# A change to a kernel

A Trainium2 kernel in Tile. Each change is traced through the code before it is run; then its result is given, and at the end why.

## The inputs

From the reference program:

~~~python
D_MODEL = 2048
BATCH = 1
SEQ = 256
DEPTH = 1
DEC_BATCH = 8
DEC_SEQ = 4
PAST_LEN = 2048
PAGE_SIZE = 128
D_MIX = D_MODEL
CONV_CH = D_MIX // 2
HGRN_WIDTH = D_MIX - CONV_CH
CONV_WIDTH = 31
HGRN_HEAD_K = 128
HGRN_HEAD_V = 128
HGRN_HEADS = HGRN_WIDTH // HGRN_HEAD_K
HGRN_CHUNK = 64
N_GROUPS = 4
EXPERTS_PER_GROUP = 8
N_EXPERTS = N_GROUPS * EXPERTS_PER_GROUP
TOP_K_IN_GROUP = 2
D_EXPERT = D_MODEL // 4
EPS = 1e-6
IN_COLS = 2 * CONV_CH + 2 * HGRN_HEADS * HGRN_HEAD_K + 2 * HGRN_HEADS * HGRN_HEAD_V
kernel_name = "hybrid_conformerconv_hgrn2_hmoe_step"
_drawn_inputs = setup_inputs
def setup_inputs(seed: int = 0) -> dict:
    key = jax.random.key(seed)
    ks = jax.random.split(key, 24)
    def nrm(k, shape, scale):
        return jax.random.normal(k, shape, jnp.float32) * scale
    return {
        'x_prompt': nrm(ks[0], (BATCH, SEQ, D_MODEL), 1.0),
        'x_sample': nrm(ks[1], (DEC_BATCH, DEC_SEQ, D_MODEL), 1.0),
        'state_conv': nrm(ks[2], (DEPTH, DEC_BATCH, CONV_WIDTH - 1, CONV_CH), 0.5),
        'state_hgrn': nrm(ks[3], (DEPTH, DEC_BATCH, HGRN_HEADS, HGRN_HEAD_K, HGRN_HEAD_V), 0.1),
        'norm_mix': 1.0 + nrm(ks[4], (DEPTH, D_MODEL), 0.02),
        'w_in': nrm(ks[5], (DEPTH, D_MODEL, IN_COLS), D_MODEL ** -0.5),
        'w_dw': nrm(ks[6], (DEPTH, CONV_WIDTH, CONV_CH), CONV_WIDTH ** -0.5),
        'b_dw': nrm(ks[7], (DEPTH, CONV_CH), 0.02),
        'ln_conv_g': 1.0 + nrm(ks[8], (DEPTH, CONV_CH), 0.02),
        'ln_conv_b': nrm(ks[9], (DEPTH, CONV_CH), 0.02),
        'lb_logits': nrm(ks[10], (DEPTH + 1, HGRN_HEADS * HGRN_HEAD_K), 0.5),
        'hgrn_norm_g': 1.0 + nrm(ks[11], (DEPTH, HGRN_HEAD_V), 0.02),
        'w_out': nrm(ks[12], (DEPTH, D_MIX, D_MODEL), D_MIX ** -0.5),
        'norm_ffn': 1.0 + nrm(ks[13], (DEPTH, D_MODEL), 0.02),
        'w_router_group': nrm(ks[14], (DEPTH, D_MODEL, N_GROUPS), D_MODEL ** -0.5),
        'b_router_group': nrm(ks[15], (DEPTH, N_GROUPS), 0.01),
        'w_router_expert': nrm(ks[16], (DEPTH, D_MODEL, N_EXPERTS), D_MODEL ** -0.5),
        'b_router_expert': nrm(ks[17], (DEPTH, N_EXPERTS), 0.01),
        'w_exp_gate': nrm(ks[18], (DEPTH, N_EXPERTS, D_MODEL, D_EXPERT), D_MODEL ** -0.5),
        'w_exp_up': nrm(ks[19], (DEPTH, N_EXPERTS, D_MODEL, D_EXPERT), D_MODEL ** -0.5),
        'w_exp_down': nrm(ks[20], (DEPTH, N_EXPERTS, D_EXPERT, D_MODEL), D_EXPERT ** -0.5),
        'norm_final': 1.0 + nrm(ks[21], (D_MODEL,), 0.02),
    }
def setup_inputs(seed=0):
    import zlib
    import numpy as np
    out = dict(_drawn_inputs(seed))
    spreads = {}
    factors = {'hgrn_norm_g': 13.645,
     'b_router_group': 200.0,
     'b_router_expert': 15.128,
     'norm_final': 20.909,
     'b_dw': 3.614,
     'ln_conv_g': 11.065,
     'ln_conv_b': 5.492,
     'norm_ffn': 4.046}
    for name, (base, spread) in spreads.items():
        noise = np.random.default_rng([zlib.crc32(name.encode()), seed]).standard_normal(out[name].shape)
        drawn = base * np.exp(spread * noise) if base else spread * noise
        out[name] = __import__('jax').numpy.asarray(drawn.astype(out[name].dtype))
    for name, factor in factors.items():
        out[name] = (out[name] * factor).astype(out[name].dtype)
    return out
~~~

## The kernel

This version passes the check below. Parts that the changes do not touch are left out, as marked.

~~~python
from contextlib import ExitStack, nullcontext
import numpy as np
import concourse.bass as bass
import concourse.tile as tile
from concourse import mybir
from concourse._compat import with_exitstack
F32 = mybir.dt.float32
F32R = mybir.dt.float32r
BF16 = mybir.dt.bfloat16
I32 = mybir.dt.int32
AF = mybir.ActivationFunctionType
ALU = mybir.AluOpType
AX = mybir.AxisListType
PSUM = bass.MemoryType.PSUM
D = 2048
KT = 16
NP = 256
NS = 32
N = NP + NS
TT = 96
NT = 3
CW = 31
NE = 32
# ... lines 24 to 42 left out
VB = 2
# ... lines 44 to 49 left out
KORD = list(range(8, 16)) + list(range(8))
EPS = 1e-6
LNEXP = "natural_log_exp_and_others"
def constants():
# ... lines 54 to 79 left out
    for i, d in enumerate((f, g)):
        o = 0
        for k, v in d.items():
# ... lines 83 to 87 left out
    m = [np.tile(x[:, (p // h) % 2 == 1], (1, 2)) for x, h in zip(m, (1, 2, 4, 8, 16))] + small
# ... lines 89 to 97 left out
def trunk_step(ctx: ExitStack, tc: tile.TileContext, a, o):
    nc = tc.nc
    V, S, G, T = nc.vector, nc.scalar, nc.gpsimd, nc.tensor
    const = ctx.enter_context(tc.tile_pool(name="const", bufs=1))
    S.preload_act_table_set(LNEXP)
    ident = const.tile([128, 128], F32, name="ident")
    S.dma_start(out=ident, in_=a["id"])
    def C(name):
        i, lo, hi = COFF[name]
        return (cr if i else cf)[:, lo:hi]
# ... lines 108 to 113 left out
    wr = const.tile([128, KT * 36 + 28], F32, name="wr")
# ... lines 115 to 118 left out
    e64 = const.tile([TT, NE], BF16, name="e64")
# ... lines 120 to 122 left out
    psz = ctx.enter_context(tc.tile_pool(name="psz", bufs=1, space=PSUM))
    ps_stack = [ExitStack()]
    ps_now = {}
    def banks(**tags):
# ... lines 127 to 129 left out
        ps_now.update(tags, pool=ps_stack[0].enter_context(tc.tile_pool(name="psb", bufs=1, space=PSUM)))
    def bank(tag):
        if tag == "z":
            return psz.tile([128, 512], F32, name=tag, tag=tag, bufs=2)
        return ps_now["pool"].tile([128, 512], F32, name=tag, tag=tag, bufs=ps_now[tag])
    banks(**PS0)
    NSLOT = {"raw": 3, "hi": 2, "lo": 2}
    slots = ctx.enter_context(tc.tile_pool(name="slots", bufs=1))
    def wslot(tag, dt=F32):
        if tag[0] == "x":
            return xsl.tile([128, 2048], F32, name=tag, tag=tag, bufs=XA if tag == "xa" else XB)
        return slots.tile([128, 2048], dt, name=tag, tag=tag, bufs=NSLOT[tag])
    def lnexp():
        return tc.issue_after(S.preload_act_table_set(LNEXP).ins)
    def rsqrt(dst, src, scale, t, n):
        m, y = t[:, 0], t[:, 1]
        V.tensor_scalar(m, src, scale, EPS, op0=ALU.mult, op1=ALU.add)
        S.activation(y, src, AF.Ln, scale=scale, bias=eps[:n])
        S.activation(y, y, AF.Exp, scale=-0.5)
        y2 = t[:, 2]
        V.tensor_mul(y2, y, y)
        V.scalar_tensor_tensor(m, y2, -0.5, m, op0=ALU.mult, op1=ALU.mult)
        V.scalar_tensor_tensor(dst, m, 1.5, y, op0=ALU.add, op1=ALU.mult)
    early, loads = [], []
    def load_cols(src, c):
        w = wslot("raw").rearrange("p (k c) -> p k c", c=128)
        loads.append(nc.sync.dma_start(out=w, in_=src[:, :, c * 128:(c + 1) * 128]).ins)
        return w
    def project(src, c, xh, xl, xf=None, tag="z"):
        w = early.pop(0) if early else load_cols(src, c)
        if xf is not None:
            ps = bank("z")
# ... lines 162 to 167 stand in the diff
            while x_end:
                order.enter_context(tc.issue_after(x_end.pop().ins))
# ... lines 170 to 184 stand in the diff
            if lane and lane[0][2]():
                try:
                    next(lane[0][1])
                except StopIteration:
                    lane.pop(0)
    def finish(upto=None):
        while any(upto in (None, name) for lane in lanes.values() for name, _, _ in lane):
            advance()
    cl = ctx.enter_context(tc.tile_pool(name="cl", bufs=1))
    def half(pool, name, tag, dt=F32):
        return pool.tile([128, 8, N], dt, name=name, tag=tag)
    def cols(*hs):
        return [h[:, k] for h in hs for k in range(8)]
# ... lines 198 to 200 left out
    c1 = s1.enter_context(tc.tile_pool(name="c1", bufs=1))
# ... lines 202 to 208 left out
    hp = s1.enter_context(tc.tile_pool(name="hp", bufs=1))
    hlo = cols(half(hp, "hla", "l0", F32R), half(hp, "hlb", "l1", F32R))
    hT = cols(half(hp, "ha", "c0"), half(hp, "hb", "c1"))
    xs = ExitStack()
    xp = xs.enter_context(tc.tile_pool(name="xp", bufs=1))
    xt = xp.tile([TT, NT, D], F32, name="xt")
    x0, x1 = a["x_prompt"][0], a["x_sample"].rearrange("b t d -> (b t) d")
    def load_x(h):
        cs = slice(h * 1024, (h + 1) * 1024)
        for t in range(2):
            nc.sync.dma_start(out=xt[:, t, cs], in_=x0[t * TT:(t + 1) * TT, cs])
        nc.sync.dma_start(out=xt[0:64, 2, cs], in_=x0[192:256, cs])
        nc.sync.dma_start(out=xt[64:96, 2, cs], in_=x1[:, cs])
# ... lines 222 to 231 left out
    early += [load_cols(w_in, c) for c in FIRST]
# ... lines 233 to 235 left out
    pb = bank("gsm")
    par_t = T.transpose(pb[:, :NPAR], prow, ident[:NPAR, :NPAR])
    V.tensor_copy(par, pb[:, :NPAR])
    nmix, bdw, lng, lnb, lbl, nffn, hng = (par[:, 0:16], par[:, 16:24], par[:, 24:32], par[:, 32:40],
# ... lines 240 to 245 left out
    def xpose(k, copy):
        pb = bank("tp")
        for t in range(NT):
            T.transpose(pb[:, t * TT:(t + 1) * TT], xt[:, t, k * 128:(k + 1) * 128], ident[:TT, :TT])
        copy(xT[k], pb[:, :N])
    for h in range(2):
        for t in range(NT):
            xv = xt[:, t, h * 1024:(h + 1) * 1024]
            if t < 2:
                S.activation(junk, xv, AF.Square, accum_out=ssq[:, t, h:h + 1])
            else:
                V.scalar_tensor_tensor(junk2, xv, 1.0, xv, op0=ALU.mult, op1=ALU.mult, accum_out=ssq[:, t, h:h + 1])
        if h == 0:
            for k in range(8):
                xpose(k, S.copy if k % 4 == 3 else V.tensor_copy)
    V.reduce_sum(rstd, ssq, axis=AX.X)
    rsqrt(rstd, rstd, 1.0 / D, rt, TT)
    pb = bank("tp")
    for t in range(NT):
        T.transpose(pb[:, t * TT:(t + 1) * TT], rstd[:, t:t + 1].to_broadcast([TT, 128]), ident[:TT, :TT])
    rb = xp.tile([128, N], F32, name="rb")
    V.tensor_copy(rb, pb[:, :N])
    with tc.issue_after(par_t.ins):
        for k in range(8, KT):
            xpose(k, S.copy)
    for k in range(KT):
        V.scalar_tensor_tensor(hT[k], xT[k], nmix[:, k:k + 1], rb, op0=ALU.mult, op1=ALU.mult)
        x_end = [S.copy(hhi[k], hT[k])]
# ... lines 274 to 279 stand in the diff
    S.copy(wdw.rearrange("p j w -> p (j w)"), pb[:, :8 * CW])
    lt = xp.tile([128, 4, 8], F32, name="lt")
    V.tensor_max(lt[:, 0], lbl[:, 0:8], lbl[:, 8:16])
    V.tensor_sub(lt[:, 1], lbl[:, 0:8], lt[:, 0])
    V.tensor_sub(lt[:, 2], lbl[:, 8:16], lt[:, 0])
    S.activation(lt[:, 1:3], lt[:, 1:3], AF.Exp)
    V.tensor_add(lt[:, 3], lt[:, 1], lt[:, 2])
    V.reciprocal(lt[:, 3], lt[:, 3])
    V.tensor_mul(lbc, lt[:, 1], lt[:, 3])
    V.tensor_scalar(oml, lbc, -1.0, 1.0, op0=ALU.mult, op1=ALU.add)
    V.tensor_scalar(nom, oml, -1.0, None, op0=ALU.mult)
# ... lines 291 to 293 left out
    wk = wk_stack.enter_context(tc.tile_pool(name="wk", bufs=1))
    def W(shape, name, bufs=2, dt=F32):
        return wk.tile(shape, dt, name=name, tag=name, bufs=bufs)
    xlg = const.tile([128, N], F32, name="xlg")
    def logits(ps, x, c):
        u = 64 * (c % 2)
        T.matmul(ps[u:u + 64, :N], wr[:, c * 36:c * 36 + 64], x, start=c < 2, stop=c >= KT - 2)
    def router_rows():
        V.memset(wr[:, KT * 36:], 0.0)
        wr3 = wr[:, :KT * 36].rearrange("p (k e) -> p k e", e=36)
        nc.sync.dma_start(out=wr3[:, :, 0:4], in_=a["w_router_group"][0].rearrange("(k p) e -> p k e", p=128))
# ... lines 305 to 311 stand in the diff
                    in_=a["state_conv"][0, :, 4:30].rearrange("b w c -> b (w c)"))
    def x_logits(_):
        router_rows()
        ps = bank("tp")
        for c in range(KT):
            logits(ps, xT[c], c)
        S.copy(xlg, ps[:, :N])
    stv = a["state_conv"][0].rearrange("(g b) w c -> (b w) g c", g=2)
    nz = [0]
    def zcol(c):
        nz[0] += 1
        return project(w_in, c, hhi, hlo, hT if nz[0] <= 2 else None)
    conv_in = {}
    npd = [0, None]
    def conv_z(j):
        stc = W([120, 2, 128], "stc")
        G.dma_start(out=stc, in_=stv[:, :, j * 128:(j + 1) * 128])
        ps = zcol(8 + j)
        sg = W([128, N], "sg")
        with tc.high_priority():
            S.activation(sg, ps, AF.Sigmoid)
        ps = zcol(j)
# ... lines 334 to 336 left out
        us = W([128, NS], "us")
        with tc.high_priority():
            V.tensor_mul(ep[:, 30:], ps[:, :NP], sg[:, :NP])
            V.tensor_mul(us, ps[:, NP:], sg[:, NP:])
        S.copy(es[:, :, 30:34], us.rearrange("p (b t) -> p b t", t=4))
        tp = bank("tp")
        for g in range(2):
            T.transpose(tp[:, g * 120:(g + 1) * 120], stc[:, g], ident[:120, :120])
        S.copy(es[:, :, 0:30], tp[:, :240].rearrange("p (b w) -> p b w", w=30))
        tp = bank("tp")
        T.transpose(tp[:30, 0:128], ep[:, NP:NP + 30], ident)
        T.matmul(tp[32:64, 0:128], us, ident, start=True, stop=True)
        uc = W([64, 128], "uc", 1)
        S.copy(uc[:30], tp[:30, 0:128])
        S.copy(uc[32:64], tp[32:64, 0:128])
# ... lines 352 to 354 left out
    def conv_taps(j):
        ep, es = conv_in.pop(j)
        if j == 0:
            catc.append(half(hp, "catc", "c0"))
        cr = catc[0][:, j]
        tot = None
        for w0 in range(0, CW - NSTT, 4):
            pd = cl.tile([128, 2, 4, NP], F32, name="pd", tag=f"t{npd[0] // 2 % 2}") if npd[0] % 2 == 0 else npd[1]
            npd[1] = pd
            pg = pd[:, npd[0] % 2]
            npd[0] += 1
            for i in range(4):
                w = w0 + i
                S.activation(pg[:, i], ep[:, w:w + NP], AF.Identity, scale=wdw[:, j, w:w + 1],
                             bias=bdw[:, j:j + 1] if w == 0 else 0.0)
            if tot is None:
# ... lines 371 to 376 left out
        for w in range(CW - NSTT, CW):
            V.scalar_tensor_tensor(cr[:, :NP], ep[:, w:w + NP], wdw[:, j, w:w + 1], cr[:, :NP],
                                   op0=ALU.mult, op1=ALU.add)
        for u in range(2):
            pr = W([128, 496], "pr", 1).rearrange("p (t b w) -> p t b w", t=2, b=8)
            for t in range(2):
                V.tensor_mul(pr[:, t], es[:, :, 2 * u + t:2 * u + t + CW],
                             wdw[:, j, None, :].to_broadcast([128, 8, CW]))
            V.reduce_sum(cr[:, NP:].rearrange("p (b t) -> p t b", t=4)[:, 2 * u:2 * u + 2], pr, axis=AX.X)
        V.tensor_scalar(cr[:, NP:], cr[:, NP:], bdw[:, j:j + 1], None, op0=ALU.add)
    catc, cath, parts_hl = [], [], []
    def split(src, j, hi, lo):
        S.copy(hi[:, j], src[:, j])
        V.tensor_sub(lo[:, j], src[:, j], hi[:, j].bitcast(F32))
    def mean(x):
        ps = bank("tp")
# ... lines 393 to 397 left out
        ps = bank("tp")
        T.matmul(ps[:, :N], C("s4").to_broadcast([128, 128]), m4, start=True, stop=True)
        return ps
    def norm_mean(_):
        craw = catc[0]
        pm = mean(lambda j: craw[:, j])
        for j in range(8):
            V.tensor_sub(craw[:, j], craw[:, j], pm[:, :N])
            sqs.append(W([128, N], "sqc", 4))
            ins = S.activation(sqs[j], craw[:, j], AF.Square)
        sqs.append(ins)
    def norm_var(_):
        sqi = sqs.pop()
# ... lines 411 to 419 left out
        S.activation(x, x, AF.Silu, scale=lng[:, j:j + 1], bias=lnb[:, j:j + 1])
# ... lines 421 to 427 left out
        ps = zcol(40 + j)
# ... lines 429 to 434 left out
    def gated(j):
        gt = grp.pop(("gt", j))
        rs = grp["rs", j // 4]
        hh = j % 4
# ... lines 439 to 458 left out
        ps = zcol(24 + j)
# ... lines 460 to 463 left out
        S.activation(fg, sg, AF.Identity, scale=oml[:, j:j + 1], bias=lbc[:, j:j + 1])
        k = W([128, N], "k")
        S.activation(k, sg, AF.Identity, scale=nom[:, j:j + 1], bias=oml[:, j:j + 1])
# ... lines 467 to 471 left out
        ps = zcol(16 + j)
# ... lines 473 to 479 left out
        ps = zcol(32 + j)
# ... lines 481 to 493 left out
    def attend(j):
        k, q, qf, v, fg, td = parts.pop(j)
        hh = j % 4
# ... lines 497 to 502 left out
        att = W([128, 3, 128], "att")
# ... lines 504 to 511 left out
        def grow(k, qf, h):
            m = N if h < 4 else NP
            n = m // (2 * h)
            k2, q2 = W([128, N], "kv", VB), W([128, N], "qv", VB)
# ... lines 516 to 533 left out
        k1, qf1 = grow(k, qf, 1)
# ... lines 535 to 539 left out
        k2, qf2 = grow(k1, qf1, 2)
# ... lines 541 to 580 left out
        tp = bank("tp").rearrange("p (a b) -> p a b", b=128)
# ... lines 582 to 611 left out
    def sample(gi):
# ... lines 613 to 615 left out
        att = W([128, 32], "atts", 1)
# ... lines 617 to 640 left out
    def pair_state(p, up=None):
        gps, qes = grp["ps"], grp["q"]
        hs = (2 * p, 2 * p + 1)
# ... lines 644 to 650 left out
        for b in range(8):
            for h in hs:
                hh = h % 4
# ... lines 654 to 657 left out
        for h in hs:
            V.tensor_mul(s0[h], s0[h], dec[:, h, :, None].to_broadcast([128, 8, 128]))
            for u in range(2):
                pn = bank("att")
# ... lines 662 to 672 left out
    def sample_out(gi, tok, att4):
# ... lines 674 to 679 left out
        S.copy(cath[0][:, gi * 4:gi * 4 + 4, NP:], po[:, 0:128].rearrange("p (h t) -> p h t", t=32))
        sq = W([128, 128], "sqs", 1)
        sqi = S.activation(sq, po[:, 0:128], AF.Square)
        T.matmul(gps[:, 488:489], sq, on128[:, 0:1], start=True, stop=True)
        grp["ms", gi] = gps
        grp["msi", gi] = sqi
    late = []
    def later(f, urge=False):
        def run(j):
            with tc.high_priority() if urge else nullcontext():
# ... lines 690 to 696 left out
    for step in ("h0 H0 c0 h1 H1 x t0 c1 h2 H2 t1 c2 h3 H3 t2 c3 s0 R0 h4 H4 t3 c4 h5 H5 p2 t4 c5 c6 h6 H6 t5 c7 t6 h7 H7 t7 R1 g0 a0 g1 a1 m v g2 a2 g3 a3 f0 f1 f2 f3 f4 f5 f6 f7 g4 g5 a4 a5 g6 g7 a6 a7").split():
        kind, j = step[0], int(step[1:] or 0)
        if kind in beside:
            lane = "a" if kind == "a" else "m" if kind in "mvf" else "H"
            ready = (lambda j=j: ("rs", j // 4) in grp) if kind == "a" else lambda: True
            lanes[lane].append((step, beside[kind](j), ready))
# ... lines 703 to 711 left out
    sm = ctx.enter_context(tc.tile_pool(name="sm", bufs=1))
    acc = sm.tile([TT, NT, D], F32, name="acc")
    xsl = ctx.enter_context(tc.tile_pool(name="xs", bufs=1))
    p2 = ExitStack()
    w2 = p2.enter_context(tc.tile_pool(name="w2", bufs=1))
    chi, clo = cols(chc, parts_hl[0]), cols(clc, parts_hl[1])
    for t in range(2):
        nc.sync.dma_start(out=acc[:, t], in_=x0[t * TT:(t + 1) * TT])
    nc.sync.dma_start(out=acc[0:64, 2], in_=x0[192:256])
    nc.sync.dma_start(out=acc[64:96, 2], in_=x1)
    ssq2 = sm.tile([TT, NT, KT], F32, name="ssq2")
    w_out = a["w_out"][0].rearrange("(k p) c -> p k c", p=128)
    prl = bank("o")
# ... lines 725 to 736 left out
    npm = sm.tile([128, KT], F32, name="npm")
    nc.sync.dma_start(out=npm.rearrange("p (q i) -> p q i", i=4),
                      in_=a["norm_ffn"].rearrange("l (q p i) -> p (l q) i", p=128, i=4))
    def wlast(es, q, cuts):
        ws = [xslot().rearrange("p (k c) -> p k c", c=512) for _ in es]
        for i in range(cuts):
            ks = slice(i * 4 // cuts, (i + 1) * 4 // cuts)
            for w, e in zip(ws, es):
                src = wlv[bass.ds(e, 1), q, :, ks].rearrange("e p k c -> (e p) k c")
                nc.sync.dma_start(out=w[:, ks], in_=src)
# ... lines 747 to 751 left out
            return ahead.pop((which, who(e), q))
        view = (wgv, wuv, wdv[:, q // 2])[which]
        i = q % 2 if which == 2 else q
        w = xslot(over).rearrange("p (k c) -> p k c", c=1024 if which == 2 else 512)
        src = view[e, i] if isinstance(e, int) else view[bass.ds(e, 1), i].rearrange("e p k c -> (e p) k c")
        queue.dma_start(out=w, in_=src)
        return w
    ltok, ldec = late
# ... lines 760 to 766 stand in the diff
                              in_=a["state_hgrn"][0, :, 4 + hh].rearrange("b d v -> d b v"))
    def late_scale():
        for hh in range(4):
            V.tensor_mul(ls0[hh // 2][:, hh % 2], ls0[hh // 2][:, hh % 2],
# ... lines 771 to 798 stand in the diff
            which, q, e = i // 2 % 2, i // 4, i % 2
        else:
            n = len(es)
# ... lines 802 to 812 stand in the diff
        tp = bank("tp").rearrange("p (a b) -> p a b", b=128)
# ... lines 814 to 831 stand in the diff
        if c == LATE + 5:
            with tc.issue_after(vi.ins):
                late_scale()
# ... lines 835 to 845 stand in the diff
        return w2.tile(shape, dt, name=name)
    def b3(x, n):
        return x[:, :, None].to_broadcast([TT, NT, n])
    rs2 = sv([TT, NT], "rs2")
    rt2 = sv([TT, 3, NT], "rt2")
    V.reduce_sum(rs2, ssq2, axis=AX.X)
    with ahead_ln:
        rsqrt(rs2, rs2, 1.0 / D, rt2, TT)
    lg = sv([TT, NT, 36], "lg")
    V.tensor_add(xlg, xlg, prl[:, :N])
    tp = bank("tp")
    for t in range(NT):
        sel = T.matmul(tp[:TT, t * 36:(t + 1) * 36], xlg[:, t * TT:(t + 1) * TT], C("sel"), start=True, stop=True)
    for t in range(NT):
        V.scalar_tensor_tensor(lg[:, t], tp[:TT, t * 36:(t + 1) * 36], rs2[:, t:t + 1], rbias,
                               op0=ALU.mult, op1=ALU.add)
# ... lines 862 to 873 stand in the diff
    V.reduce_max(gm, gl, axis=AX.X)
    ohg = sv([TT, NT, 4], "ohg")
    V.tensor_tensor(ohg, gl, b3(gm, 4), op=ALU.is_equal)
    V.scalar_tensor_tensor(ohg, ohg, -1000.0, iot[:, None, :4].to_broadcast([TT, NT, 4]), op0=ALU.mult, op1=ALU.add)
    gf = tv([TT, NT], "gf")
    V.tensor_reduce(gf, ohg, axis=AX.X, op=ALU.min)
    V.tensor_tensor(ohg, ohg, b3(gf, 4), op=ALU.is_equal)
# ... lines 881 to 883 left out
    el = sv([TT, NT, 8], "el")
    V.reduce_sum(el, eg, axis=AX.X)
# ... lines 886 to 890 left out
    V.scalar_tensor_tensor(bf1, df1, 0.0, C("tri8")[:TT, None, :].to_broadcast([TT, NT, 64]),
                           op0=ALU.is_equal, op1=ALU.mult)
    V.scalar_tensor_tensor(bf1, df1, 0.0, bf1, op0=ALU.is_gt, op1=ALU.add)
    od = sv([TT, NT, 8], "od")
    V.reduce_sum(od, bf, axis=AX.X)
    def b4(x):
        return x.to_broadcast([TT, NT, 4, 8])
    pk = sv([TT, 3, NT, 8], "pk")
    V.tensor_scalar(pk[:, 2], od, 1.5, None, op0=ALU.is_lt)
    mb = tv([TT, NT, NE], "mb", BF16)
    V.tensor_mul(mb.rearrange("p t (g e) -> p t g e", e=8), b4(pk[:, 2, :, None, :]), b4(ohg[:, :, :, None]))
    nm = tv([TT, NT, 2], "nm")
    V.tensor_scalar(nm, mb[:, :, 0:2], -float(EXB), float(EXB), op0=ALU.mult, op1=ALU.add)
    pr, pn = bank("o"), bank("tp")
    for t in range(NT):
        T.matmul(pr[:TT, t * NE:(t + 1) * NE], onb, e64, start=True, stop=False)
        for u in range(t):
            T.matmul(pr[:TT, t * NE:(t + 1) * NE], onb, mb[:, u], start=False, stop=False)
# ... lines 909 to 914 stand in the diff
    key = sv([TT, 2, NT], "key")
    rows = sv([128, 4, N], "rows")
    xei = sv([1, 2 * XPAIRS + 1], "xei", I32)
    eid = sv([1, NE - NST], "eid", I32)
    def weights():
        ge = sv([TT, NT, 4], "ge")
        V.tensor_sub(ge, gl, b3(gm, 4))
        S.activation(ge, ge, AF.Exp)
        v1, v2 = sv([TT, NT], "v1"), sv([TT, NT], "v2")
        V.reduce_max(v1, el, axis=AX.X)
        V.tensor_mul(od, pk[:, 1], el)
        V.reduce_sum(v2, od, axis=AX.X)
        pt = sv([TT, NT], "pt")
        V.reduce_sum(pt, ge, axis=AX.X)
        V.reciprocal(pt, pt)
        wts = sv([TT, 2, NT], "wts")
        dd = sv([TT, NT], "dd")
# ... lines 932 to 938 left out
    def slot_rows(wts):
        for i, src in enumerate((key[:, 0], key[:, 1], wts[:, 0], wts[:, 1])):
            pb = bank("z")
            for t in range(NT):
                in_turn(T.transpose, pb[:, t * TT:(t + 1) * TT], src[:, t:t + 1].to_broadcast([TT, 128]), ident[:TT, :TT])
            nc.any.tensor_copy(rows[:, i], pb[:, :N])
    p2.close()
    ek = ctx.enter_context(tc.tile_pool(name="ek", bufs=1))
    def X(shape, name, bufs=2, dt=F32):
        return ek.tile(shape, dt, name=name, tag=name, bufs=bufs)
    last_mm = [None]
    def in_turn(f, *args, **kw):
        with tc.issue_after(last_mm[0]) if last_mm[0] is not None else nullcontext():
            i = f(*args, **kw)
        last_mm[0] = i.ins
        return i
    def mm(*args, **kw):
        return in_turn(T.matmul, *args, **kw)
    def keys():
# ... lines 958 to 973 stand in the diff
        rk = e3[:, 0:m]
        nj = e3[:, m:2 * m]
        V.scalar_tensor_tensor(nj, cnt[:, NST:], float(NE), iot[:, :m], op0=ALU.mult, op1=ALU.subtract)
        gt = e2[:, 96:96 + m * m].rearrange("p (e f) -> p e f", f=m)
        V.tensor_tensor(gt, nj[:, None, :].to_broadcast([TT, m, m]), nj[:, :, None].to_broadcast([TT, m, m]),
                        op=ALU.is_gt)
        V.reduce_sum(rk, gt, axis=AX.X)
        V.tensor_copy(cap, C("cap")[:TT])
        V.tensor_copy(base, C("base")[:TT])
        t1 = e3[:, 2 * m:3 * m]
        V.tensor_scalar(t1, rk, 2 * NDP - 0.5, -0.5 * CAP, op0=ALU.is_ge, op1=ALU.mult)
        V.tensor_add(cap[:, NST:], cap[:, NST:], t1)
        V.tensor_scalar(t1, rk, 0.5 * CAP, NDP * float(CAP), op0=ALU.mult, op1=ALU.min)
        V.scalar_tensor_tensor(t1, rk, 0.5 * CAP, t1, op0=ALU.mult, op1=ALU.add)
        V.tensor_scalar(base[:, NST:], t1, float(NST * CAP), None, op0=ALU.add)
        nx4 = e2[:, 96 + m * m:96 + m * m + 4 * NE].rearrange("p (e i) -> p e i", i=4)
        V.scalar_tensor_tensor(far, cnt, float(CAP), cap, op0=ALU.add, op1=ALU.subtract)
        V.tensor_tensor(nx4, far[:, :, None].to_broadcast([TT, NE, 4]),
                        C("thr")[:TT, None, :].to_broadcast([TT, NE, 4]), op=ALU.is_gt)
        V.reduce_sum(far, nx4, axis=AX.X)
        xs1 = e3[:, 4 * m:4 * m + NE + 1]
        V.memset(xs1[:, 0:1], 0.0)
        V.tensor_tensor_scan(xs1[:, 1:], C("ones")[:TT], far, 0.0, op0=ALU.mult, op1=ALU.add)
        V.tensor_add(lim, C("base")[:TT], cap)
        V.tensor_sub(shift, base, C("base")[:TT])
        V.scalar_tensor_tensor(far, xs1[:, :NE], float(CAP), lim, op0=ALU.mult, op1=ALU.subtract)
        V.scalar_tensor_tensor(far, far, float(EXB), shift, op0=ALU.add, op1=ALU.subtract)
        k3 = e3[:, 100:100 + 18].rearrange("p (a i t) -> p a i t", a=3, i=2)
        for n, v in enumerate((lim, shift, far)):
            V.tensor_mul(pd.rearrange("p i t e -> p (i t) e"), oh.rearrange("p i t e -> p (i t) e"),
                         v[:, None, :].to_broadcast([TT, 2 * NT, NE]))
            V.reduce_sum(k3[:, n], pd, axis=AX.X)
        V.tensor_tensor(k3[:, 0], key, k3[:, 0], op=ALU.is_ge)
        V.tensor_mul(k3[:, 0], k3[:, 0], k3[:, 2])
        V.tensor_add(key, key, k3[:, 1])
        V.tensor_add(key, key, k3[:, 0])
        return rk, xs1, gt
    def ids(rk, xs1, gt):
        m = NE - NST
        g = gt[0:1]
        V.tensor_tensor(g, rk[0:1, None, :].to_broadcast([1, m, m]),
                        C("iota")[0:1, 0:m, None].to_broadcast([1, m, m]), op=ALU.is_equal)
        V.tensor_mul(g, g, C("iota")[0:1, None, NST:NE].to_broadcast([1, m, m]))
# ... lines 1017 to 1020 left out
        xid = ek.tile([1, n, NE], F32, name="xid", tag="hid", bufs=1)
        V.tensor_tensor(xid, xs1[0:1, None, 1:].to_broadcast([1, n, NE]),
                        C("iota")[0:1, 0:n, None].to_broadcast([1, n, NE]), op=ALU.is_le)
        V.reduce_sum(xe[:, m:m + n], xid, axis=AX.X)
        V.tensor_scalar(xe[:, m:m + n], xe[:, m:m + n], float(NE - 1), None, op0=ALU.min)
        V.tensor_copy(xe[:, m + n:m + n + 1], xs1[0:1, NE:NE + 1])
        V.tensor_copy(xei, xe[:, m:m + n + 1])
    class Block:
# ... lines 1029 to 1032 left out
        def rows(self, u):
            return slice(self.w * u, self.w * (u + 1))
# ... lines 1035 to 1046 left out
        def gather(self, q):
            if q == 0:
                self.xg = cl.tile([128, KT, 128], F32, name="xg", tag="t3")
            pb = bank("tp").rearrange("p (a b) -> p a b", b=128)
            for i in range(4):
                k = 4 * q + i
                for t in range(NT):
                    mm(pb[:, i], h2[t][:, k * 128:(k + 1) * 128], self.P[:, t], start=t == 0, stop=t == NT - 1)
            return V.tensor_mul(self.xg[:, 4 * q:4 * q + 4], pb, npm[:, 4 * q:4 * q + 4, None].to_broadcast([128, 4, 128]))
        def gu(self, vi, q):
# ... lines 1057 to 1059 left out
            for i in range(4):
                k = 4 * q + i
                for u, w in enumerate(ws):
                    mi = mm(self.pg[vi][self.rows(u)], self.xg[:, k, self.rows(u)], w[:, i],
                            start=k == 0, stop=k == KT - 1)
            return mi
        def slots(self):
            sc = X([128, 1], "sc")
            V.tensor_scalar(sc, C("pcol"), float(self.base), None, op0=ALU.add)
            pj = X([128, N], "pj", 1)
            self.wc = wc = X([128, 3], "wc")
            for i in range(2):
                V.scalar_tensor_tensor(pj, rows[:, i], sc, rows[:, 2 + i], op0=ALU.is_equal, op1=ALU.mult,
                                       accum_out=wc[:, i:i + 1])
# ... lines 1074 to 1082 left out
        def turn(self):
            pb = bank("tp").rearrange("p (a b) -> p a b", b=128)
            for f in range(4):
                in_turn(T.transpose, pb[:, f], self.hid[:, f * 128:(f + 1) * 128], ident)
            self.hd = X([128, 4, 128], "hd", 1)
            S.copy(self.hd, pb)
        def down(self, h, g):
            if g == 0:
                self.py = [bank("o") for _ in range(2)]
            ws = [wload(2, e, 2 * h + g, self.over) for e in self.e]
            for k in range(2):
                f = 2 * g + k
                for c in range(2):
                    for u, w in enumerate(ws):
                        mm(self.py[c][self.rows(u)], self.hd[:, f, self.rows(u)],
                           w[:, k, c * 512:(c + 1) * 512], start=f == 0, stop=f == 3)
        def out(self, c, py):
            yh, yl = X([128, 512], "yh", 2, F32R), X([128, 512], "yl", 2, F32R)
            S.activation(yh, py, AF.Copy, scale=self.wc[:, 2:3])
            V.scalar_tensor_tensor(yl, py, self.wc[:, 2:3], yh.bitcast(F32), op0=ALU.mult, op1=ALU.subtract)
            self.y[c] = (yh, yl)
        def combine(self, c, tags):
            ps = [bank(tags[t]) for t in range(NT)]
            for t in range(NT):
                for i, y in enumerate(self.y[c]):
                    mm(ps[t][:TT], self.PT[:, t * TT:(t + 1) * TT], y, start=i == 0, stop=i == 1)
            for t in range(NT):
                av = acc[:, t, c * 512:(c + 1) * 512]
                V.tensor_add(av, av, ps[t][:TT])
    CT = ("z", "z", "tp")
# ... lines 1113 to 1121 left out
        py = p.py
        p.combine(1, CT)
        return py
    def pair_alone(p):
        p.onehot()
        p.gather(0)
        for vi in range(2):
            for q in range(4):
                p.gu(vi, q)
                if vi == 0 and q < 3:
# ... lines 1132 to 1135 left out
        py = pair_down(p)
        for c in (2, 3):
            p.out(c, py[c - 2])
            p.combine(c, CT)
    def in_a_row(ps, first=False, last=False):
        prev, py = None, None
        for n, p in enumerate(ps):
            end = last and n == len(ps) - 1
            nxt = ps[n + 1] if n + 1 < len(ps) else None
            if n == 0:
# ... lines 1146 to 1154 stand in the diff
            for i, (vi, q) in enumerate(steps):
                p.gu(vi, q)
# ... lines 1157 to 1163 stand in the diff
                            ids(*k)
                if prev is not None and i < 2:
                    prev.out(2 + i, py[i])
                    prev.combine(2 + i, CT)
                if i == 3:
                    if nxt is not None:
                        nxt.onehot()
                    if end:
                        final_weights()
                    if first and n == 0:
# ... lines 1174 to 1179 left out
            if nxt is not None:
# ... lines 1181 to 1183 left out
            if nxt is not None:
                nxt.gather(2)
            py = pair_down(p, (lambda: nxt.gather(3)) if nxt is not None else lambda: None)
# ... lines 1187 to 1190 left out
    def last_down(p, si):
        with tc.issue_after(si.ins):
            fin["pre"] = lnexp()
        p.turn()
        for c in range(4):
            ws = wlast(p.e, c, CUTS if c >= CUT0 else 1)
            py = bank("o")
            for f in range(4):
                for u, w in enumerate(ws):
# ... lines 1200 to 1202 left out
            for t in range(NT):
                pz = fin["pz"][t] if c == 3 else bank("att" if (3 * c + t) % 2 else "z")
                for i, y in enumerate((yh, yl)):
                    mm(pz[:TT], p.PT[:, t * TT:(t + 1) * TT], y, start=i == 0 and c < 3, stop=i == 1)
                if c < 3:
                    av = acc[:, t, c * 512:(c + 1) * 512]
                    V.tensor_add(av, av, pz[:TT])
            final_chunk(c)
            if c == 2:
                fin["pz"] = [bank(tag) for tag in ("att", "z", "att")]
                for t in range(NT):
                    mm(fin["pz"][t][:TT], ident[:TT, :TT], acc[:, t, 3 * 512:], start=True, stop=False)
    fin = {}
    def final_weights():
        row = cl.tile([1, D], F32, name="nfr", tag="t0")
        G.dma_start(out=row, in_=a["norm_final"][None, :])
        one = X([1, TT], "one", 1)
        V.memset(one, 1.0)
        fin["nf"] = cl.tile([TT, D], F32, name="nf", tag="t1")
        for c in range(4):
            pz = bank("z")
            T.matmul(pz[:TT], one, row[:, c * 512:(c + 1) * 512], start=True, stop=True)
            S.copy(fin["nf"][:, c * 512:(c + 1) * 512], pz[:TT])
        fin["jk"] = cl.tile([TT, 4, 512], F32, name="jk", tag="t2")
        fin["fs"] = X([TT, NT, 4], "fs", 1)
    def final_chunk(c):
        cs = slice(c * 512, (c + 1) * 512)
        nf, jk, fs = fin["nf"], fin["jk"], fin["fs"]
        for t in range(NT):
            av = acc[:, t, cs] if c < 3 else fin["pz"][t][:TT]
            S.activation(jk[:, t], av, AF.Square, accum_out=fs[:, t, c:c + 1])
            if c < 3:
                V.tensor_mul(av, av, nf[:, cs])
# ... lines 1236 to 1238 left out
        V.reduce_sum(rf, fs, axis=AX.X)
# ... lines 1240 to 1297 left out
    last_mm[0] = None
# ... lines 1299 to 1327 left out
~~~

## The check

Each version is built for the chip and then run in the instruction-level simulator with its race detector on. The run must end, and the outputs must be finite and agree with the reference within bounds. A version can fail by a data race, a semaphore race, a deadlock, NaN or inf, wrong values, a read of memory that it has not written, or a refusal by the build. The simulator fills memory that was never written with NaN and refuses most reads of bytes that still belong to an earlier tile. Tile gives a tile its slot at its first write; tiles of one tag take their slots in the order in which the code first writes them, while other ready work may be reordered; a deadlock over slots is found when the kernel is built. The race detector takes semaphore waits and drains, with what follows from them, as order. Queue order serves between TensorE's matmuls and transposes, except in the row-tile case below; on another engine it does not order a compute instruction's write after an earlier compute instruction's read, whatever the distance. It also counts as data races, when nothing orders them, two engines on one PSUM bank and 32-partition quadrant, reads included; two matmuls from different row tiles of one tiling mode into one bank and quadrant; and two Pool instructions in which different Q7 cores both read or both write the same 16 partitions, the cores being counted from each operand's start partition. A wait on an engine's compute instruction covers its earlier compute instructions. Most reads of SBUF or PSUM bytes last written under another tensor's name are refused, padding included.

## Change 1, to the kernel above

~~~diff
--- before.py
+++ after.py
@@ -162,6 +162,11 @@
             for k in range(KT):
                 T.matmul(ps[:, :N], w[:, k], xf[k], start=k == 0, stop=k == KT - 1)
             return ps[:, :N]
+        whl = halves(w)
+        ps = bank(tag)
+        products(ps, whl, xh, xl, KORD)
+        return ps[:, :N]
+    def halves(w):
         wh = wslot("hi", F32R).rearrange("p (k c) -> p k c", c=128)
         wl = wslot("lo", F32R).rearrange("p (k c) -> p k c", c=128)
         with tc.high_priority(LOPRI), ExitStack() as order:
@@ -170,15 +175,18 @@
             for h in range(NSPLIT):
                 ks = slice(h * KT // NSPLIT, (h + 1) * KT // NSPLIT)
                 S.copy(wh[:, ks], w[:, ks])
-                V.tensor_sub(wl[:, ks], w[:, ks], wh[:, ks].bitcast(F32))
-        ps = bank(tag)
-        for i, k in enumerate(KORD):
-            T.matmul(ps[:, :N], wh[:, k], xh[k], start=i == 0, stop=False)
+                lo_last[0] = V.tensor_sub(wl[:, ks], w[:, ks], wh[:, ks].bitcast(F32)).ins
+        return wh, wl
+    lo_last = [None]
+    def products(ps, whl, xh, xl, ks, first=True, last=True):
+        wh, wl = whl
+        for i, k in enumerate(ks):
+            T.matmul(ps[:, :N], wh[:, k], xh[k], start=first and i == 0, stop=False)
             T.matmul(ps[:, :N], wh[:, k], xl[k], start=False, stop=False)
-            T.matmul(ps[:, :N], wl[:, k], xh[k], start=False, stop=i == KT - 1)
+            mi = T.matmul(ps[:, :N], wl[:, k], xh[k], start=False, stop=last and i == len(ks) - 1)
             if i % SIDE == SIDE - 1:
                 advance()
-        return ps[:, :N]
+        return mi
     lanes = {"H": [], "m": [], "a": []}
     def advance():
         for lane in lanes.values():
@@ -274,6 +282,7 @@
     for k in range(KT):
         i = V.tensor_sub(hlo[k], hT[k], hhi[k].bitcast(F32))
     x_end.append(i)
+    x_last = i.ins
     pb = bank("gsm")
     for j in range(8):
         T.transpose(pb[:, j * CW:(j + 1) * CW], wdr[:, j * 128:(j + 1) * 128], ident[:CW, :CW])
@@ -305,7 +314,8 @@
         nc.sync.dma_start(out=wr3[:, :, 4:36], in_=a["w_router_expert"][0].rearrange("(k p) e -> p k e", p=128))
         nc.sync.dma_start(out=rbias[:, 0:4], in_=a["b_router_group"].to_broadcast([TT, 4]))
         nc.sync.dma_start(out=rbias[:, 4:36], in_=a["b_router_expert"].to_broadcast([TT, 32]))
-        V.tensor_mul(wr3, wr3, nffn[:, :, None].to_broadcast([128, KT, 36]))
+        with tc.issue_after(x_last):
+            V.tensor_mul(wr3, wr3, nffn[:, :, None].to_broadcast([128, KT, 36]))
         nc.sync.dma_start(out=cr, in_=a["cr"])
         V.memset(onb, 1.0)
         nc.sync.dma_start(out=o["new_conv_sample"][0, :, 0:26].rearrange("b w c -> b (w c)"),
@@ -760,7 +770,6 @@
     lt2 = [wslot("xb") for _ in range(3)]
     ls0 = [x.rearrange("p (h b v) -> p h b v", h=2, b=8) for x in (lt2[0], lt2[2])]
     lvx = lt2[1][:, :1024].rearrange("p (b v) -> p b v", b=8)
-    lkm = lt2[1][:, 1024:1536].rearrange("p (h d) -> p h d", h=4)
     def late_loads():
         for hh in range(4):
             nc.sync.dma_start(out=ls0[hh // 2][:, hh % 2],
@@ -771,28 +780,30 @@
                          ldec[:, hh, :, None].to_broadcast([128, 8, 128]))
         V.tensor_mul(lvx, ltok[:, None, 1].to_broadcast([128, 8, 128]),
                      C("bv2")[:, :, None].to_broadcast([128, 8, 128]))
-        V.tensor_mul(lkm, ltok[:, None, 0].to_broadcast([128, 4, 128]),
-                     C("hm2")[:, :, None].to_broadcast([128, 4, 128]))
     def late_out(hh):
         G.dma_start(out=o["new_hgrn_sample"][0, :, 4 + hh].rearrange("b d v -> d b v"), in_=ls0[hh // 2][:, hh % 2])
-    def late_state(hh, tag, whole):
-        pns = []
+    def late_products(hs, tags, whole):
+        pns = {(hh, u): bank(tag) for (hh, u), tag in zip([(hh, u) for u in range(2) for hh in hs], tags)}
+        for (hh, u), pn in pns.items():
+            r = slice(32 * hh, 32 * hh + 32)
+            mi = T.matmul(pn, ltok[r, 0], lvx[r, 4 * u:4 * u + 4], start=True, stop=not whole)
+        if whole:
+            for (hh, u), pn in pns.items():
+                mi = T.matmul(pn, ident, late_part(hh, u), start=False, stop=True)
+        return pns, mi
+    def late_part(hh, u):
+        return ls0[hh // 2][:, hh % 2, 4 * u:4 * u + 4]
+    def late_take(hh, pns, whole):
         for u in range(2):
-            su = ls0[hh // 2][:, hh % 2, 4 * u:4 * u + 4]
-            pn = bank(tag)
-            T.matmul(pn, lkm[:, hh], lvx[:, 4 * u:4 * u + 4], start=True, stop=not whole)
-            if whole:
-                T.matmul(pn, ident, su, start=False, stop=True)
-                S.copy(su, pn.rearrange("p (b v) -> p b v", v=128))
-            pns.append(pn)
-        if whole:
-            late_out(hh)
-        return pns
-    def late_add(hh, pns):
-        for u, pn in enumerate(pns):
-            su = ls0[hh // 2][:, hh % 2, 4 * u:4 * u + 4]
-            V.tensor_add(su, su, pn.rearrange("p (b v) -> p b v", v=128))
+            su, pn = late_part(hh, u), pns[hh, u].rearrange("p (b v) -> p b v", v=128)
+            if whole == "scalar":
+                i = S.copy(su, pn)
+            elif whole:
+                i = V.tensor_copy(su, pn)
+            else:
+                i = V.tensor_add(su, su, pn)
         late_out(hh)
+        return i
     ahead = {}
     def load_ahead(i, es=None, queue=nc.sync):
         if es is None:
@@ -802,11 +813,22 @@
             which, q, e = i // (4 * n), i % (4 * n) // n, es[i % n]
         ahead[which, who(e), q] = wload(which, e, q, queue=queue)
     xcs = {}
-    def out_chunk(c):
-        with tc.high_priority() if c < 2 else nullcontext():
-            ps = project(w_out, c, chi, clo, tag=("z", "z", "att", "att")[c % 4])
+    def out_copy(c, ps):
         xcs[c] = w2.tile([128, N], F32, name="xc", tag="xc", bufs=3)
         V.tensor_copy(xcs[c], ps)
+    def out_chunk(c):
+        out_copy(c, project(w_out, c, chi, clo, tag=("z", "z", "att", "att")[c % 4]))
+    def out_first():
+        with tc.high_priority():
+            pw = [(bank("z"), halves(load_cols(w_out, c))) for c in range(2)]
+            k1, k2, k3 = KORD[:6], KORD[8:], KORD[6:8]
+            for ps, whl in pw:
+                mi = products(ps, whl, chi, clo, k1, last=False)
+            for c, (ps, whl) in enumerate(pw):
+                with tc.issue_after(mi.ins):
+                    products(ps, whl, chi, clo, k2, first=False, last=False)
+                    mi = products(ps, whl, chi, clo, k3, first=False)
+                out_copy(c, ps[:, :N])
     def out_rest(c):
         xc = xcs.pop(c)
         logits(prl, xc, c)
@@ -814,18 +836,24 @@
         for t in range(NT):
             T.transpose(tp[:TT, t], xc[:, t * TT:(t + 1) * TT], ident)
         cs = slice(c * 128, (c + 1) * 128)
-        vi = V.tensor_add(acc[:, :, cs], acc[:, :, cs], tp[:TT, 0:3])
-        jk = w2.tile([TT, 128], F32, name="jk", tag="jk", bufs=2)
+        with tc.issue_after(lo_last[0]) if c == 0 else nullcontext():
+            vi = V.tensor_add(acc[:, :, cs], acc[:, :, cs], tp[:TT, 0:3])
+        jk = [w2.tile([TT, 128], F32, name="jk", tag="jk", bufs=2) for _ in range(2 if c == KT - 1 else 1)]
         for t in range(NT):
-            sqi = S.activation(jk, acc[:, t, cs], AF.Square, accum_out=ssq2[:, t, c:c + 1])
+            av = acc[:, t, cs]
+            if c == KT - 1 and t == 0:
+                V.scalar_tensor_tensor(jk[1], av, 1.0, av, op0=ALU.mult, op1=ALU.mult, accum_out=ssq2[:, t, c:c + 1])
+            else:
+                sqi = S.activation(jk[0], av, AF.Square, accum_out=ssq2[:, t, c:c + 1])
         return vi, sqi
-    for c in range(KT):
+    out_first()
+    for c in range(2, KT):
         out_chunk(c)
-        if c == 0:
-            continue
-        if c >= 2:
-            for d in (0, 1) if c == 2 else (c - 1,):
-                vi, sqi = out_rest(d)
+        for d in () if c == 2 else (0, 1, 2, 3) if c == 3 else (c,):
+            if c == KT - 1:
+                with tc.issue_after(sqi.ins):
+                    ahead_ln = lnexp()
+            vi, sqi = out_rest(d)
         if c == LATE:
             with tc.issue_after(loads[-1]):
                 late_loads()
@@ -835,11 +863,6 @@
         if PRE <= c < PRE + XA + XB - 3:
             with tc.issue_after(loads[-1]):
                 load_ahead(c - PRE)
-    with tc.issue_after(sqi.ins):
-        ahead_ln = lnexp()
-    out_rest(KT - 1)
-    for hh in range(2):
-        late_state(hh, "z", True)
     def sv(shape, name, dt=F32):
         return sm.tile(shape, dt, name=name)
     def tv(shape, name, dt=F32):
@@ -862,12 +885,18 @@
     h2 = [cl.tile([TT, D], F32, name=f"h2{t}", tag=f"t{t}") for t in range(NT)]
     def by_four(x, inner):
         return x.rearrange("a (q p i) -> a q i p" if inner else "a (q i p) -> a q i p", p=128, i=4)
+    with tc.issue_after(sel.ins):
+        late_01, _ = late_products((0, 1), ("z", "att", "z", "att"), True)
+    taken = None
     for q in range(4):
         us = slice(q * 512, q * 512 + 512)
         for t in range(NT):
-            h2_last = S.activation(by_four(h2[t][:, us], 0), by_four(acc[:, t, us], 1), AF.Copy, scale=rs2[:, t:t + 1])
-    with tc.issue_after(sel.ins):
-        late_pn = [late_state(2, "att", False), late_state(3, "z", False)]
+            with tc.issue_after(taken) if taken is not None else nullcontext():
+                h2_last = S.activation(by_four(h2[t][:, us], 0), by_four(acc[:, t, us], 1), AF.Copy,
+                                       scale=rs2[:, t:t + 1])
+        if q == 0:
+            with tc.issue_after(h2_last.ins):
+                taken = late_take(0, late_01, "scalar").ins
     iot = C("iota")[:TT]
     gl = lg[:, :, 0:4]
     gm = sv([TT, NT], "gm")
@@ -909,6 +938,9 @@
         T.matmul(pr[:TT, t * NE:(t + 1) * NE], trib, mb[:, t], start=False, stop=True)
     for u in range(NT):
         T.matmul(pn[:TT, :NE], onb, mb[:, u], start=u == 0, stop=u == NT - 1)
+    places = sv([TT, 4 * NE], "places")
+    S.copy(places[:, :3 * NE], pr[:TT, :3 * NE])
+    S.copy(places[:, 3 * NE:], pn[:TT, :NE])
     place = pr[:TT, 0:96].rearrange("p (t e) -> p t e", e=NE)
     key01 = sv([TT, NT, 2], "key01")
     V.tensor_add(key01, nm, place[:, :, 0:2])
@@ -958,16 +990,14 @@
         def E(tag):
             return ek.tile([TT, 288 if tag in ("pj", "PT") else 512], F32, name="k" + tag, tag=tag, bufs=1)
         e1, e2, e3, e4 = E("hid"), E("hd"), E("pj"), E("PT")
-        V.tensor_copy(e2[:, 0:96], pr[:TT, 0:96])
-        cnt = e4[:, 0:NE]
-        V.tensor_copy(cnt, pn[:TT, :NE])
+        cnt = places[:, 3 * NE:]
         oh = e1[:, 0:192].rearrange("p (i t e) -> p i t e", i=2, e=NE)
         pd = e1[:, 192:384].rearrange("p (i t e) -> p i t e", i=2, e=NE)
         for i in range(2):
             V.tensor_scalar(pk[:, i], od, float(i), None, op0=ALU.is_equal)
             V.tensor_mul(oh[:, i].rearrange("p t (g e) -> p t g e", e=8), b4(pk[:, i, :, None, :]),
                          b4(ohg[:, :, :, None]))
-        V.tensor_mul(pd, oh, e2[:, 0:96].rearrange("p (t e) -> p t e", e=NE)[:, None].to_broadcast([TT, 2, NT, NE]))
+        V.tensor_mul(pd, oh, places[:, :3 * NE].rearrange("p (t e) -> p t e", e=NE)[:, None].to_broadcast([TT, 2, NT, NE]))
         V.reduce_sum(key, pd, axis=AX.X)
         m = NE - NST
         cap, base, lim, shift, far = (e4[:, i * NE:(i + 1) * NE] for i in range(1, 6))
@@ -1146,9 +1176,15 @@
                 pi = p.onehot()
                 if first:
                     with tc.issue_after(pi.ins):
-                        for hh, pns in enumerate(late_pn):
-                            late_add(2 + hh, pns)
+                        late_take(1, late_01, True)
                 g0 = p.gather(0)
+                if first:
+                    with tc.issue_after(last_mm[0]):
+                        late_23, last = late_products((2, 3), ("z", "o", "z", "o"), False)
+                    last_mm[0] = last.ins
+                    with tc.issue_after(g0.ins):
+                        for hh in (2, 3):
+                            k0 = late_take(hh, late_23, False)
             steps = [(vi, q) for vi in range(2) for q in range(4)]
             if n == 0 and first:
                 steps = [(vi, q) for q in range(4) for vi in range(2)]
@@ -1157,7 +1193,7 @@
                 if n == 0 and vi == 0 and q < 3:
                     g1 = p.gather(q + 1)
                     if first and q == 0:
-                        with tc.issue_after(g0.ins):
+                        with tc.issue_after(k0.ins):
                             k = keys()
                         with tc.issue_after(g1.ins), tc.issue_after(h2_last.ins):
                             wts = weights()
~~~

### Trace

1. The hunks, in order.
- `project` is split into `halves` (tags "hi", "lo") and `products`; `lo_last` is recorded.
- `x_last` is recorded, and the `wr3` multiply is queued behind it.
- `lkm` and its multiply are removed.
- `late_products`/`late_take` replace `late_state`/`late_add`; the matmul becomes `ltok[r, 0]` × `lvx[r, ...]` on 32 partitions.
- `out_first` opens two "z" banks for chunks 0 and 1.
- `out_rest` gains an issue edge, a second `jk`, and one VectorE square.
- The loop starts at 2; `out_rest(c)` follows `out_chunk(c)`; `lnexp` moves.
- `late_01` uses z, att, z, att; head 0 is taken by ScalarE among the `h2` copies.
- `places` is new in `sm`; `keys` reads it.
- `in_a_row` takes head 1, then runs `late_23` on z, o, z, o.

2. Do "xc" slots suffice? `xc` has `bufs=3`. `out_first` writes xc0 and xc1, and c=2 writes xc2 with `d in ()`. At c=3, `out_chunk(3)` writes xc3 before `out_rest` of 0, 1, 2, 3 in code order: four live tiles on three slots. `V.tensor_copy(xcs[3], ps)` needs xc0 released. The readers of xc0 are `logits(prl, xc, 0)` and three transposes, all on TensorE. They need `prl` (opened earlier) and a "tp" bank, which is not held by anything that waits on xc3. Tile may reorder ready work, so xc0's readers run first. The order of first writes within the tag is fixed, and 0, 1, 2, 3 is kept.

3. Does the new edge close a cycle there? `vi` of c=0 follows `lo_last[0]`, which at that point is the last `tensor_sub` of chunk 3's `halves`. That needs "hi"/"lo" slot (3 mod 2), freed when chunk 1's products end in `out_first`; no xc is involved. The chain continues: `vi`(0) frees its tp, `out_rest(1)` and `(2)` follow, and the xc3 copy waits only for xc0's TensorE readers. No cycle forms. From c=4 to 15 each xc is written and consumed in one trip.

4. Does `out_first` accumulate correctly? `KORD` = 8..15, 0..7. k1 = 8..13, k2 = 0..7, k3 = 14, 15: sixteen indices, each once. `start` is set only on k1's first matmul (`first and i == 0`). `stop` is `last and i == len(ks) - 1`, true only in k3. The two groups sit in separate "z" tiles (`bufs=2`), so neither start clears the other's bits. Two `halves` calls use both "hi" and both "lo" slots, and two of three "raw". Chunks 2 and 3 use "att", chunk 4 uses "z" after `out_copy(0)`. `advance()` finds lanes whose state is set in lines left out.

5. The logits and squares. `logits` runs c = 0..15 in order, `start=c < 2` on partitions 0–63 and 64–127, which are different quadrants. `ssq2[:, t, c]` is written for all 16 c. For c=15, t=0, VectorE writes `jk[1]` and `ssq2[:, 0, 15]`, with both inputs from partition 0. Both `jk` tiles fit `bufs=2` and wait only on the squares of c=13 and c=14. `sqi` exists at c=15 from `out_rest(14)`, and `vi` exists from c=3 for `LATE + 5`. The value of `LATE` is left out.

6. Are the values of the new late matmul the same? The old form contracted 128 partitions with `lkm[:, hh]` = `ltok[:, 0]` × `hm2`. The new form contracts partitions 32hh..32hh+31. They agree if `hm2` selects those rows; 4 heads × 32 tokens = 128 fits, but the constant is left out. Both operands start at the same partition, 0, 32, 64 or 96, which the Trainium skill, TensorE: Matmul & The Clock Gate, gives as legal tile positions.

7. Do row tiles meet in one bank within a call? The dict order is (0,0) z, (1,0) att, (0,1) z, (1,1) att. Each is its own live tile, so rows 0 and 32 write different banks. The second matmul `T.matmul(pn, ident, late_part(hh, u), start=False, stop=True)` has K=128, a different tiling mode, and queue order serves it. The first writes all 128 partitions × 512 columns with `start=True`, so the second adds. In `late_23`, head 2 (row 64) takes z, z and head 3 (row 96) takes o, o.

8. Do row tiles meet across calls? `late_23` reuses the two z banks that head 0 wrote from row 0, now from row 64, in the same mode. Between them stands `late_take(0, ..., "scalar")`: `S.copy` waits on the `ident` matmul, which covers the earlier TensorE work, and the slot's reuse waits on that copy. The chain is made of semaphores, provided Tile emits the wait for the released reader, which is its slot rule.

9. PSUM slots. Head 0 holds z, z until the ScalarE copies after q=0. Head 1 holds att, att until `late_take(1)` after `onehot`; the body of `onehot` is left out. `late_23` takes two "o" tiles. `Block.down` holds two, so "o" has at least two slots. Its holders are `prl` (released at `V.tensor_add(xlg, xlg, prl)`) and `pr`. The readers of `pr` are now `S.copy(places...)` and `key01`, and those of `pn` only `S.copy`; none needs `keys`. Had `keys` still read `pr`, its edge behind `k0` would close a cycle if both "o" tiles of `late_23` had to be live at once; the `places` copy removes that. `slot_rows` takes z after `keys`, which follows `k0`; z is freed by `late_take(2)`. `gu`'s banks are left out; `late_take(2, 3)` depends only on `g0`, `late_23` and the scaled state, so "o" is freed regardless.

10. Do two engines meet on `pr`'s bank? `S.copy(places[:, :96], pr[:TT, :96])` reads it, and the neighbouring `V.tensor_add(key01, nm, place[:, :, 0:2])` reads it too. The Trainium skill, PSUM — Partial Sum Buffer, warns that read against read collides on one bank and quadrant. Both reads are of one tile, and Tile serializes same-bank pairs of two engines within a tensor. `pn` is read by ScalarE alone.

11. Is `places` written before use? Columns 0–95 and 96–127 are both written on 96 partitions before `keys`. `e2[:, 96:]` and `e4[:, 32:192]` are still written by `keys` before their reads; the dropped ranges have no printed reader left. Growth is 512 bytes per partition.

12. ScalarE order. `taken` follows `h2_last` of q=0 and precedes q=1..3. It needs `late_01`, which needs `late_scale` and banks freed by `out_copy`; none needs `h2`. `ls0` is written by `late_loads`, scaled, read by the `ident` matmul and then overwritten, all tracked under one tile. The `wr3` edge to `x_last` points backwards only.

13. Weighing. No printed line gives a certain fault. The riskiest new point is the fourth `xc` on three slots, a possible build deadlock; it is closed by xc0's readers, `logits(prl, xc, c)` and the transposes, needing nothing from xc3. Next comes the two-engine read of `pr`, closed by both reads being on one tile, then the 32-row matmuls. The forecast is a pass.

Verdict before the run: it passes the check (chance of passing: 66 in 100).

### Result

The version deadlocked.

~~~text
DeadlockException: Deadlock detected!
Tile nfr_10172 (needed by I-10173, InstDMACopy from kernel.py::1254) is waiting for a slot of tag 't0' of pool 'cl' (bufs=1); all of that tag's slots are held by h20_6204.
Tile one_12251 (needed by I-12252, InstMemset from kernel.py::1256) is waiting for a slot of tag 'one' (without tag= or offset=, a tile's tag is its name) of pool 'ek' (bufs=1); all of that tag's slots are held by one_10174.
Tile xb_10552 (needed by I-10553, InstDMACopy from kernel.py::767) is waiting for a slot of tag 'xb' (without tag= or offset=, a tile's tag is its name) of pool 'xs' (bufs=5); all of that tag's slots are held by xb_10356, xb_10357, xb_10461, xb_10462, xb_10463.
If the tiles on a line above must be live at the same time, raise bufs= for their tag or give some of them another tag.
  line 1361, in kernel: nc, arrays = build(inputs)
  line 1356, in build: with tile.TileContext(nc, schedule_with_timeline_sim=True) as tc:
~~~

## Trying a fix

The message shows `final_weights` traced twice: `nfr_10172` and `one_10174` come from one call, `one_12251` from a later one. Between them `wload` still loads weights (`xb_10552`), so blocks follow the first call. `nfr` needs tag `t0`, but `h20_6204` holds it, very likely because gathers of those later blocks still read `h2[0]`. They stand behind matmuls that wait for `nfr`, probably through the z banks. The change's line `late_23, last = late_products(...)` sets it off: `last` is a parameter of `in_a_row`. In the row with `first` it becomes an instruction, which is truthy, so `end = last and n == len(ps) - 1` holds at that row's final block and calls `final_weights` early. The repair must leave the parameter alone; a name of its own does so and keeps the order. No other printed new name hides a parameter.

~~~diff
--- before.py
+++ after.py
@@ -1181,6 +1181,6 @@
                 if first:
                     with tc.issue_after(last_mm[0]):
-                        late_23, last = late_products((2, 3), ("z", "o", "z", "o"), False)
-                    last_mm[0] = last.ins
+                        late_23, late_mm = late_products((2, 3), ("z", "o", "z", "o"), False)
+                    last_mm[0] = late_mm.ins
                     with tc.issue_after(g0.ins):
                         for hh in (2, 3):
~~~

With `last` left as passed, a row without `last=True` no longer takes the `end` path, so `nfr`, `one` and whatever else hangs on `end` are traced only in the final row, after which no gather needs `h20`. The patch adds no tile, edge or byte. What remains is what the early deadlock could hide: the 32-row matmuls across row tiles, the reuse of the z and o banks, the constant `hm2`, and the reads of `pr`. A pass is likely. Chance of passing: 80 in 100.

The patched version passed the check.

The run confirms the cause: renaming the target alone ends the deadlock. It does not test the path through the z banks, nor that later gathers hold `h20_6204`; both rested on left-out calls, as the likely in the try says. The patch cures the fault and gives up nothing of the change; it adds no edge and no tile. The patched version was not run on a chip. No other printed place needs mending.

## Why change 1 failed

The rule comes from the code. A parameter of a Python function is an ordinary local name, and an assignment to it in one trip of a loop holds for all later trips. A flag such as `last` that receives an instruction, as here, tests true from then on, whatever the caller passed. In the first kernel the matmul results sat in `late_pn` and `last` was never assigned, so `final_weights` kept to the caller's flag.

On a chip. The build stops while the instructions are being ordered, so no program exists and nothing reaches a chip.

The trace in hindsight. No step visited the assignment target. Step 1 reduced the hunk to "`in_a_row` takes head 1, then runs `late_23` on z, o, z, o", and steps 7 to 9 followed only its banks. No step asked whether both names on the left of `late_23, last = ...` were new. The printed signature has `last=False`, and the lines below it read the flag. `final_weights` takes tags "t0", "t1" and "t2", the tags of `h2`, which a reader could have checked next.

Step 13's "No printed line gives a certain fault" overlooks the rebinding, which the diff prints, although its effect rests on calls that are left out. Its choice of the fourth `xc` as "the riskiest new point" was wrong, and so was its forecast. The risks it ranked (four `xc` tiles on three slots, two engines reading `pr`, the 32-row matmuls) all stand in the patched version, which passed; that pass settles nothing about the chip. Step 9's statement that `keys` reading `pr` "would close a cycle" holds only if "o" has exactly two slots and both "o" tiles must be live at once; the printed lines give at least two slots.

To carry over. When a change adds an assignment inside an existing function, check each target name against the function's parameters and later reads. If it rebinds a flag, follow the branch that flag guards and see which tile tags it takes while their holders still have readers.
